# A change to a kernel

A Trainium2 kernel in raw Bass. Each change is traced through the code before it is run; then its result is given, and at the end why.

## The inputs

From the reference program:

~~~python
D_MODEL = 1024
BATCH = 1
SEQ = 1024
DEPTH = 1
DEC_BATCH = 1
DEC_SEQ = 32
PAST_LEN = 512
CHUNK = 64
EPS = 1e-6
GLA_HEADS = 4
GLA_DK = D_MODEL // 8
GLA_DV = D_MODEL // 4
GLA_LOWRANK = 16
GLA_TAU = 16.0
GLA_BLOCK = 16
DIFF_HEADS = 8
DIFF_HD = D_MODEL // (2 * DIFF_HEADS)
DIFF_VD = 2 * DIFF_HD
ROPE_THETA = 10000.0
Q_BLOCK = 128
PEER_HEADS = 8
PEER_NKEYS = 128
PEER_NEXPERTS = PEER_NKEYS * PEER_NKEYS
PEER_DKEY = 256
PEER_TOPK = 16
PEER_BLOCK = 256
GLA_QK_W = GLA_HEADS * GLA_DK
GLA_V_W = GLA_HEADS * GLA_DV
DIFF_QK_W = DIFF_HEADS * 2 * DIFF_HD
DIFF_V_W = DIFF_HEADS * DIFF_VD
IN_SIZES = (GLA_QK_W, GLA_QK_W, GLA_V_W, GLA_V_W, GLA_LOWRANK, DIFF_QK_W, DIFF_QK_W, DIFF_V_W, 2 * D_MODEL)
IN_WIDTH = 2 * GLA_QK_W + 2 * GLA_V_W + GLA_LOWRANK + 2 * DIFF_QK_W + DIFF_V_W + 2 * D_MODEL
kernel_name = 'hybrid_gla_diffattn_peer_stream_step'
F32 = jnp.float32
~~~

The reference program's inputs, by name, type and shape:

~~~text
x_prompt: float32 [1, 1024, 1024]
x_sample: float32 [1, 32, 1024]
c_prompt: float32 [1, 1024]
c_sample: float32 [1, 1024]
cache_k: float32 [1, 1, 512, 8, 128]
cache_v: float32 [1, 1, 512, 8, 128]
state_gla: float32 [1, 1, 4, 128, 256]
norm1_gain: float32 [1, 1024]
norm2_gain: float32 [1, 1024]
w_mod: float32 [1, 1024, 6144]
b_mod: float32 [1, 6144]
w_in: float32 [1, 1024, 8208]
w_alpha: float32 [1, 16, 512]
b_alpha: float32 [1, 512]
gla_gain: float32 [1, 256]
w_gla_out: float32 [1, 1024, 1024]
q_gain: float32 [1, 2, 64]
k_gain: float32 [1, 2, 64]
lam_q1: float32 [1, 64]
lam_k1: float32 [1, 64]
lam_q2: float32 [1, 64]
lam_k2: float32 [1, 64]
diff_gain: float32 [1, 128]
w_diff_out: float32 [1, 1024, 1024]
w_out: float32 [1, 1024, 1024]
w_pq: float32 [1, 1024, 2048]
sub_keys1: float32 [1, 128, 128]
sub_keys2: float32 [1, 128, 128]
peer_u: float32 [1, 16384, 1024]
peer_v: float32 [1, 16384, 1024]
~~~

## The kernel

This version passes the check below. Parts that the changes do not touch are left out, as marked.

~~~python
import concourse.bass as bass
from concourse import mybir
from contextlib import ExitStack
F32 = mybir.dt.float32
U32 = mybir.dt.uint32
ACT = mybir.ActivationFunctionType
ALU = mybir.AluOpType
AX = mybir.AxisListType
D = 1024
P = 128
KC = D // P
SEQ, DEC = 1024, 32
PAST = 512
NT = SEQ // P
# ... lines 15 to 17 left out
GH, GDK, GDV, GLR, GBLK = 4, 128, 256, 16, 16
GTAU = 16.0
DH, HD, VD = 8, 64, 128
LAM_INIT = 0.2
PH, NKEY, TOPK = 8, 128, 16
BANK = 512
GROUPS, GCOL = 3, TOK // 3
# ... lines 25 to 29 left out
def hold(eng, passed, sem, value):
    if isinstance(value, int) and value <= 0:
        return
    eng.wait_ge(sem, value)
    eng.sem_inc(passed, 1)
def modulation(nc, sem, d):
    CH, RING = 6 * D // BANK, 3
    with ExitStack() as ctx:
        def sb(name, shape, dt=F32):
            return ctx.enter_context(nc.sbuf_tensor(name, shape, dt))
# ... lines 40 to 45 left out
        acc = ctx.enter_context(nc.psum_tensor("mod_acc", [2, 4, BANK], F32))
# ... lines 47 to 70 left out
        def _(pe):
            pe.wait_ge(c_ready, 1)
            for c in range(CH):
# ... lines 74 to 76 left out
                for k in range(KC):
                    mm = nc.tensor.matmul(acc[:, c % 4, :], c_act[:, k, :], w[c % RING][:, k, :],
# ... lines 79 to 91 left out
def norm_in(nc, sem, d, hT):
    with ExitStack() as ctx:
        def sb(name, shape, dt=F32):
            return ctx.enter_context(nc.sbuf_tensor(name, shape, dt))
        ident = sb("n1_ident", [P, P])
# ... lines 97 to 103 left out
        squared, mean_ready, rstd_ready, scaled, h_ready, turned, placed, consts, passed = (
            sem("n1_" + n) for n in ("squared", "mean", "rstd", "scaled", "h", "turned", "placed", "consts", "passed"))
# ... lines 106 to 159 left out
def project(nc, sem, d, hT, qkT, laT):
    RING = 6
    U_T, U_L, U_A = 2 * GH * GROUPS, GROUPS, GH * GROUPS
    with ExitStack() as ctx:
        def sb(name, shape, dt=F32):
            return ctx.enter_context(nc.sbuf_tensor(name, shape, dt))
# ... lines 166 to 173 left out
        acc = [ctx.enter_context(nc.psum_tensor(f"pj_acc{i}", [P, BANK], F32)) for i in range(RING)]
# ... lines 175 to 178 left out
        made, freed, staged, passed = (sem("pj_" + n) for n in ("made", "freed", "staged", "passed"))
# ... lines 180 to 182 left out
        UN = U0 + U_A
# ... lines 184 to 218 left out
        def _(pe):
            with pe.Fori(0, GH) as r:
                for i in range(2):
                    hold(pe, passed, wt_in[i], r * 16 + 16)
                    for g in range(GROUPS):
                        u = i * GROUPS + g
                        hold(pe, passed, freed, r * RING + (u + 1))
                        for k in range(KC):
                            mm = nc.tensor.matmul(acc[u][:, 0:GCOL], wt[i][:, k, :], hT[:, k, g * GCOL:(g + 1) * GCOL],
# ... lines 228 to 230 left out
            for g in range(GROUPS):
                u = U_T + g
                pe.wait_ge(freed, u + 1)
                for k in range(KC):
                    mm = nc.tensor.matmul(acc[u % RING][0:GLR, 0:GCOL], wl[:, k, :], hT[:, k, g * GCOL:(g + 1) * GCOL],
# ... lines 236 to 245 left out
            with pe.Fori(0, 5) as r:
                for u in range(PAIR):
# ... lines 248 to 251 left out
                    for k in range(KC):
                        mm = nc.tensor.matmul(acc[(UN + u) % RING][:], hT[:, k, t * P:(t + 1) * P], wn[c][:, k, :],
# ... lines 254 to 309 left out
def gla(nc, sem, d, qkT, laT, oaT):
    NB = P // GBLK
    OFF = [GBLK * i * (i + 1) // 2 for i in range(NB + 1)]
    with ExitStack() as ctx:
        def sb(name, shape, dt=F32):
            return ctx.enter_context(nc.sbuf_tensor(name, shape, dt))
        def ps(name, shape):
            return ctx.enter_context(nc.psum_tensor(name, shape, F32))
        ident, causal, ones = sb("gl_ident", [P, P]), sb("gl_causal", [P, P]), sb("gl_ones", [P, P])
# ... lines 319 to 332 left out
        on = sb("gl_on", [P, GH * GDV])
# ... lines 334 to 342 left out
        def at(r, u, each, c):
            return r * (2 * each) + (u * each + c)
# ... lines 345 to 378 left out
        def _(act):
            act.wait_ge(consts, 6)
            def tile(r, u, n):
                nb = n // GBLK
                for h in range(GH):
# ... lines 384 to 387 left out
                    for i in range(nb):
                        e = nc.scalar.activation(e_key[:, h, OFF[i]:OFF[i + 1]], cum[:, h, 1:GBLK * (i + 1) + 1], ACT.Exp,
                                                 scale=-1.0, bias=cum[:, h, GBLK * i:GBLK * i + 1])
# ... lines 391 to 402 left out
        def _(dve):
# ... lines 404 to 406 left out
            def tile(r, u, n):
# ... lines 408 to 433 left out
                for h in range(GH):
                    nc.vector.scalar_tensor_tensor(s[:, h, :], s[:, h, :], e_cum[:, h, n - 1:n], p_kv[:, h, :],
                                                   ALU.mult, ALU.add).then_inc(state_ready, 1)
                hold(dve, passed, squared, at(r, u, GH, GH))
                nc.vector.tensor_scalar(mse[0:n, :], ms[0:n, :], EPS, None, ALU.add).then_inc(mean_ready, 1)
# ... lines 439 to 444 left out
                nc.vector.tensor_tensor(on[0:n, :], on[0:n, :], gate[u][0:n, :], ALU.mult).then_inc(gated, 1)
            over_tiles(dve, tile)
        @block.tensor
        def _(pe):
            pe.wait_ge(small_in, 64)
            pe.wait_ge(consts, 6)
            def tile(r, u, n):
                s = state[0 if n == P else 1]
                for h in range(GH):
                    hold(pe, passed, keyed, at(r, u, GH, h + 1))
                    for i in range(n // GBLK):
                        mm = nc.tensor.matmul(p_attn[0:n, h, i * GBLK:(i + 1) * GBLK], k_blk[:, h, i, 0:n],
                                              q_blk[:, h, i * GBLK:(i + 1) * GBLK], start=True, stop=True)
                    mm.then_inc(scored, 1)
                    nc.tensor.transpose(p_k[0:n, h, :], k_end[:, h, 0:n], ident[:]).then_inc(turned_k, 1)
# ... lines 460 to 473 left out
def rope(nc, sem, d):
    N = 2 * DH
    H = HD // 2
    with ExitStack() as ctx:
        def sb(name, shape, dt=F32):
            return ctx.enter_context(nc.sbuf_tensor(name, shape, dt))
        ident = sb("rp_ident", [P, P])
# ... lines 481 to 492 left out
        (small_in, consts, squared, summed, mean_ready, rstd_ready, normed, tabled, own_done, other_done, rotated,
         turned, placed, passed) = (sem("rp_" + n) for n in names.split())
# ... lines 495 to 500 left out
        def at(r, u, each, c):
            return r * (2 * each) + (u * each + c)
# ... lines 503 to 510 left out
        def _(sp):
            sp.dma_start(ident[:], d["ident"]).then_inc(small_in, 16)
# ... lines 513 to 523 left out
            sp.dma_start(d["v_sample"][0, 0].rearrange("t h v -> t (h v)"), z_v[SEQ:SEQ + DEC, :]).then_inc(v_out, 16)
# ... lines 525 to 542 left out
        def _(act):
            def place(r, u, j, cols, name):
                hold(act, passed, turned, at(r, u, 2, j + 3))
                hold(act, passed, t_out[j], at(r, u, 16, 0))
                nc.scalar.activation(tT[j][:], p_t[j][:], ACT.Copy).then_inc(placed, 1)
                hold(act, passed, placed, at(r, u, 2, j + 3))
                act.dma_start(d[name][:, :, cols].rearrange("h p t -> p h t"), tT[j][:]).then_inc(t_out[j], 16)
            def tile(r, u, n):
                hold(act, passed, x_in[u], r * 16 + 16)
                hold(act, passed, summed, at(r, u, 1, 1))
                nc.scalar.activation(sq[:], x[u][:], ACT.Square, scale=HD ** -0.5).then_inc(squared, 1)
# ... lines 554 to 557 left out
            for c in range(PAST // P):
# ... lines 559 to 562 left out
                nc.scalar.activation(tT[j][:], p_t[j][:], ACT.Copy).then_inc(placed, 1)
# ... lines 564 to 568 left out
        def _(dve):
            dve.wait_ge(small_in, 80)
            dve.sem_inc(normed, 2)
            dve.sem_inc(summed, 1)
            def halves(ap):
                return ap.rearrange("p (m e c) -> p m e c", m=2, e=2)
            def tile(r, u, n):
# ... lines 576 to 582 left out
                for a in range(2):
                    scale = (HD ** -0.5, 1.0)[a]
# ... lines 585 to 592 left out
                nc.vector.tensor_reduce(ms[:], sq[:].rearrange("p a (g c) -> p (a g) c", c=HD), AX.X, ALU.add).then_inc(summed, 1)
                hold(dve, passed, summed, at(r, u, 1, 2))
                nc.vector.tensor_scalar(mse[:], ms[:], EPS, None, ALU.add).then_inc(mean_ready, 1)
                hold(dve, passed, rstd_ready, at(r, u, 1, 1))
                nc.vector.tensor_tensor(xn[:].rearrange("p a (g c) -> p (a g) c", c=HD), x[u][:].rearrange("p a (g c) -> p (a g) c", c=HD),
                                        rstd[:].unsqueeze(2).to_broadcast([P, 2 * N, HD]), ALU.mult).then_inc(normed, 1)
# ... lines 599 to 612 left out
                nc.vector.tensor_tensor(y[:], xa[:], xb[:], ALU.add).then_inc(rotated, 1)
            dve.sem_inc(other_done, 1)
            dve.sem_inc(turned, 2)
            dve.sem_inc(placed, 2)
# ... lines 617 to 635 left out
def attend(nc, sem, d, obT):
# ... lines 637 to 645 left out
    NU = len(UNITS)
    GRP = [(i, g) for i, (_, _, tiles, _) in enumerate(UNITS) for g in range(0, len(tiles), 4)]
    NG = len(GRP)
    assert NG % 2 == 0
    with ExitStack() as ctx:
        def sb(name, shape, dt=F32):
            return ctx.enter_context(nc.sbuf_tensor(name, shape, dt))
        def ps(name, shape):
            return ctx.enter_context(nc.psum_tensor(name, shape, F32))
        ident = sb("at_ident", [P, P])
# ... lines 656 to 674 left out
        (small_in, consts, lam_a, lam_b, lam_c, masked, recips, ratios, mixed, turned, copied, applied, out_made, out_read,
         squared, summed, mean_ready, rstd_ready, normed, gained, head_turned, head_placed, passed) = (
            sem("at_" + n) for n in names.split())
# ... lines 678 to 680 left out
        def at(r, u, each, c):
            return r * (2 * each) + (u * each + c)
        @block.sync
        def _(sp):
            sp.dma_start(ident[:], d["ident"]).then_inc(small_in, 16)
# ... lines 686 to 688 left out
            with sp.Fori(0, DH // 2) as r:
                for u in range(2):
                    hold(sp, passed, head_placed, at(r, u, 1, 1))
                    sp.dma_start(q[u][:], d["qT"][bass.ds(r * 2 + u, 1)].rearrange("o p t -> (o p) t")).then_inc(h_in[u], 16)
                    sp.dma_start(k[u][:], d["kT"][bass.ds(r * 2 + u, 1)].rearrange("o p t -> (o p) t")).then_inc(h_in[u], 16)
# ... lines 694 to 708 left out
        def _(pe):
            pe.wait_ge(small_in, 96)
            def scores(r, u, i):
                qc, n, _, chunks = UNITS[i]
                for m in range(2):
                    hold(pe, passed, exped[m], at(r, u, NU, i + 1))
                    rows = slice(m * HD, (m + 1) * HD)
                    for kc, c, w in chunks:
                        mm = nc.tensor.matmul(p_s[m][0:n, c:c + w], q[u][rows, qc:qc + n], k[u][rows, kc:kc + w],
                                              start=True, stop=True)
                    mm.then_inc(scored[m], 1)
            def apply(r, u, i):
# ... lines 721 to 723 left out
                for G in groups:
                    b, first = G % 2, GRP[G][1]
# ... lines 726 to 730 left out
                for G in groups:
                    b, first = G % 2, GRP[G][1]
                    hold(pe, passed, copied, at(r, u, NG, 2 + G + 1))
                    for j, (_, vt, w) in enumerate(tiles[first:first + 4]):
                        mm = nc.tensor.matmul(p_o[(u * NU + i) % 2][0:n, 0:VD], mixT[b][0:w, j, 0:n], v[u][0:w, vt, :],
                                              start=(first + j == 0), stop=(first + j == len(tiles) - 1))
                    mm.then_inc(applied, 1)
# ... lines 738 to 753 left out
        def _(act):
            act.wait_ge(lam_a, 3)
            nc.scalar.activation(lame[:], lams[:], ACT.Exp).then_inc(lam_b, 1)
            for m in range(2):
                act.sem_inc(exped[m], 1)
            act.sem_inc(copied, 2)
            act.sem_inc(head_placed, 2)
# ... lines 761 to 767 left out
            def copies(r, u, i):
                n = UNITS[i][1]
                for G, (a, first) in enumerate(GRP):
                    if a == i:
# ... lines 772 to 775 left out
                        nc.scalar.activation(mixT[G % 2][0:w, 0:len(part), 0:n], p_t[G % 2][0:w, 0:len(part), 0:n],
                                             ACT.Copy).then_inc(copied, 1)
            with act.Fori(0, DH // 2) as r:
                for u in range(2):
# ... lines 780 to 785 left out
                    nc.scalar.activation(sq[:], out[u][:], ACT.Square, scale=VD ** -0.5).then_inc(squared, 1)
                    hold(act, passed, head_turned, at(r, u, 1, 1))
                    nc.scalar.activation(obT[:, bass.ds(r * (2 * TOK) + u * TOK, SEQ)], p_s[0][:], ACT.Copy)
                    nc.scalar.activation(obT[:, bass.ds(r * (2 * TOK) + (u * TOK + SEQ), P)], p_s[1][:, 0:P],
                                         ACT.Copy).then_inc(head_placed, 1)
        @block.vector
        def _(dve):
            dve.wait_ge(small_in, 96)
            dve.sem_inc(applied, 2)
            dve.sem_inc(out_read, 2)
            lv = lamv[:].rearrange("p (a b) c -> p a b c", b=2)
            nc.vector.tensor_tensor(lamp[:], lv[:, :, 0, :], lv[:, :, 1, :], ALU.mult).then_inc(lam_a, 1)
            dve.wait_ge(lam_a, 1)
            nc.vector.tensor_reduce(lams[:], lamp[:], AX.X, ALU.add).then_inc(lam_a, 1)
            nc.vector.tensor_scalar(gain[:], gain[:], 1.0 - LAM_INIT, None, ALU.mult).then_inc(lam_a, 1)
# ... lines 801 to 803 left out
            nc.vector.tensor_scalar(nlam[:], nlam[:], -LAM_INIT, None, ALU.add).then_inc(lam_c, 1)
# ... lines 805 to 818 left out
            def combine(r, u, i):
# ... lines 820 to 824 left out
                nc.vector.scalar_tensor_tensor(ratio[0:n, b:b + 1], recip[0:n, b, 1:2], nlam[0:n, :], total[0:n, b, 0:1],
                                               ALU.mult, ALU.mult).then_inc(ratios, 1)
                hold(dve, passed, ratios, at(r, u, NU, i + 1))
                nc.vector.scalar_tensor_tensor(mix[0:n, 0:nk], prob[1][0:n, 0:nk], ratio[0:n, b:b + 1], prob[0][0:n, 0:nk],
                                               ALU.mult, ALU.add).then_inc(mixed, 1)
            def read_out(r, u, i):
                n, b = UNITS[i][1], (u * NU + i) % 2
                G = max(G for G, (a, _) in enumerate(GRP) if a == i)
                hold(dve, passed, applied, at(r, u, NG, 2 + G + 1))
                nc.vector.tensor_scalar(out[u][0:n, i, :], p_o[b][0:n, 0:VD], recip[0:n, b, 0:1], None,
                                        ALU.mult).then_inc(out_read, 1)
            with dve.Fori(0, DH // 2) as r:
                for u in range(2):
# ... lines 838 to 844 left out
                    nc.vector.tensor_reduce(ms[:], sq[:], AX.X, ALU.add).then_inc(summed, 1)
                    hold(dve, passed, summed, at(r, u, 1, 1))
                    nc.vector.tensor_scalar(mse[:], ms[:], EPS, None, ALU.add).then_inc(mean_ready, 1)
                    hold(dve, passed, rstd_ready, at(r, u, 1, 1))
                    nc.vector.tensor_tensor(sq[:], out[u][:], rstd[:].unsqueeze(2).to_broadcast([P, TILES, VD]),
                                            ALU.mult).then_inc(normed, 1)
                    hold(dve, passed, normed, at(r, u, 1, 1))
                    nc.vector.tensor_tensor(sq[:], sq[:], gain[:].unsqueeze(1).to_broadcast([P, TILES, VD]),
                                            ALU.mult).then_inc(gained, 1)
def merge(nc, sem, d, hT, oaT, obT):
    UNIT = 2 * GROUPS
    with ExitStack() as ctx:
        def sb(name, shape, dt=F32):
            return ctx.enter_context(nc.sbuf_tensor(name, shape, dt))
# ... lines 859 to 863 left out
        made_g, made, gated, multiplied, summed, passed = (sem("mg_" + n) for n in ("made_g", "made", "gated", "multiplied", "summed", "passed"))
# ... lines 865 to 877 left out
        def _(pe):
            with pe.Fori(0, KC // 2) as r:
                for i in range(2):
                    hold(pe, passed, w_in[i], r * 64 + 64)
                    for g in range(GROUPS):
# ... lines 883 to 885 left out
                        for n, src in enumerate((hT, hT, oaT, obT3)):
                            for k in range(KC):
                                mm = nc.tensor.matmul(p[b][n][:, 0:GCOL], w[i][n][:, k, :], src[:, k, cols],
                                                      start=(k == 0), stop=(k == KC - 1))
                            if n == 1:
                                mm.then_inc(made_g, 1)
                        mm.then_inc(made, 1)
# ... lines 893 to 903 left out
        def _(dve):
            dve.sem_inc(multiplied, 2)
            dve.sem_inc(summed, UNIT + 1 - GROUPS)
            def unit(r, u):
# ... lines 908 to 916 left out
                nc.vector.tensor_tensor(m[i][:, g * GCOL:(g + 1) * GCOL], prod[b][:, 0, :], prod[b][:, 1, :],
                                        ALU.add).then_inc(summed, 1)
# ... lines 919 to 924 left out
        def _(pool):
            with pool.Fori(0, KC // 2) as r:
                for i in range(2):
                    hold(pool, passed, summed, r * UNIT + (UNIT + 1 - GROUPS + (i + 1) * GROUPS))
                    nc.gpsimd.dma_start(d["mT"][bass.ds(r * 2 + i, 1)].rearrange("o p t -> (o p) t"), m[i][:]).then_inc(m_out[i], 16)
            for i in range(2):
                pool.wait_ge(m_out[i], 16 * KC // 2)
def mix_out(nc, sem, d, h2T):
    with ExitStack() as ctx:
        def sb(name, shape, dt=F32):
            return ctx.enter_context(nc.sbuf_tensor(name, shape, dt))
        ident, w = sb("mo_ident", [P, P]), sb("mo_w", [P, KC, D])
# ... lines 937 to 943 left out
        p_m = [ctx.enter_context(nc.psum_tensor(f"mo_pm{b}", [P, D], F32)) for b in range(2)]
        p_t = ctx.enter_context(nc.psum_tensor("mo_pt", [P, KC, P], F32))
        names = "small_in consts made scaled added squared mean rstd normed shifted turned placed passed"
        (small_in, consts, made, scaled, added, squared, mean_ready, rstd_ready, normed, shifted, turned, placed,
         passed) = (sem("mo_" + n) for n in names.split())
# ... lines 949 to 951 left out
        def at(r, u, each, c):
            return r * (2 * each) + (u * each + c)
# ... lines 954 to 963 left out
        def _(sp):
            sp.dma_start(w[:], d["w_out"][0].rearrange("(k p) n -> p k n", p=P)).then_inc(small_in, 16)
            sp.dma_start(ident[:], d["ident"]).then_inc(small_in, 16)
# ... lines 967 to 969 left out
            def tile(r, u, s):
                hold(sp, passed, added, at(r, u, 1, -1))
                sp.dma_start(mt[u][:], d["mT"][:, :, cols(r, u)].rearrange("k p t -> p k t")).then_inc(t_in[u], 16)
                if s:
                    sp.wait_ge(consts, 3)
                    sp.dma_start(x[u][0:DEC, :], d["x_sample"][0]).then_inc(t_in[u], 16)
# ... lines 976 to 979 left out
        def _(pool):
# ... lines 981 to 990 left out
            with pool.Fori(1, NT // 2) as r:
# ... lines 992 to 998 left out
        def _(pe):
            pe.wait_ge(small_in, 64)
            def tile(r, u, s):
                hold(pe, passed, t_in[u], r * 32 + 32)
                hold(pe, passed, scaled, at(r, u, 1, -1))
                for c in range(2):
                    for k in range(KC):
                        mm = nc.tensor.matmul(p_m[u][:, c * BANK:(c + 1) * BANK], mt[u][:, k, :], w[:, k, c * BANK:(c + 1) * BANK],
                                              start=(k == 0), stop=(k == KC - 1))
                mm.then_inc(made, 1)
            def turn(r, u, s):
                hold(pe, passed, shifted, at(r, u, 1, 1))
                hold(pe, passed, placed, at(r, u, 1, 0))
                for k in range(KC):
                    tr = nc.tensor.transpose(p_t[:, k, :], h2[u][:, k * P:(k + 1) * P], ident[:])
# ... lines 1014 to 1017 left out
            with pe.Fori(1, NT // 2) as r:
# ... lines 1019 to 1026 left out
        def _(act):
            def tile(r, u, s):
                hold(act, passed, added, at(r, u, 1, 1))
                nc.scalar.activation(sq[:], x1[u][:], ACT.Square, scale=D ** -0.5, accum_out=ms[:]).then_inc(squared, 1)
                hold(act, passed, turned, at(r, u, 1, 1))
                nc.scalar.activation(h2T[:, :, cols(r, u)], p_t[:], ACT.Copy).then_inc(placed, 1)
            over_tiles(act, tile)
        @block.vector
        def _(dve):
            dve.wait_ge(small_in, 64)
            def tile(r, u, s):
                hold(dve, passed, t_in[u], r * 32 + 32)
                hold(dve, passed, made, at(r, u, 1, 1))
                nc.vector.tensor_tensor(xm[:], p_m[u][:], rows[:, s, 0, :], ALU.mult).then_inc(scaled, 1)
                hold(dve, passed, scaled, at(r, u, 1, 1))
                hold(dve, passed, x1_out[u], r * 32)
                nc.vector.tensor_tensor(x1[u][:], xm[:], x[u][:], ALU.add).then_inc(added, 1)
                hold(dve, passed, squared, at(r, u, 1, 1))
                nc.vector.tensor_scalar(mse[:], ms[:], EPS, None, ALU.add).then_inc(mean_ready, 1)
                hold(dve, passed, rstd_ready, at(r, u, 1, 1))
                nc.vector.scalar_tensor_tensor(xs[:], x1[u][:], rstd[:], rows[:, s, 2, :], ALU.mult, ALU.mult).then_inc(normed, 1)
                hold(dve, passed, normed, at(r, u, 1, 1))
                hold(dve, passed, turned, at(r, u, 1, -1))
                nc.vector.tensor_tensor(h2[u][:], xs[:], rows[:, s, 1, :], ALU.add).then_inc(shifted, 1)
            over_tiles(dve, tile)
def keys(nc, sem, d, h2T):
    UNIT = 2 * GROUPS
    with ExitStack() as ctx:
        def sb(name, shape, dt=F32):
            return ctx.enter_context(nc.sbuf_tensor(name, shape, dt))
        ident = sb("ky_ident", [P, P])
# ... lines 1058 to 1061 left out
        p_q = [ctx.enter_context(nc.psum_tensor(f"ky_pq{g}", [P, BANK], F32)) for g in range(GROUPS)]
        p_s = [ctx.enter_context(nc.psum_tensor(f"ky_ps{g}", [P, GROUPS, NKEY], F32)) for g in range(TILES // 3)]
        small_in, turned, made, copied, scored, placed, passed = (
            sem("ky_" + n) for n in ("small_in", "turned", "made", "copied", "scored", "placed", "passed"))
# ... lines 1066 to 1069 left out
        def _(sp):
            sp.dma_start(ident[:], d["ident"]).then_inc(small_in, 16)
            for n, s in enumerate(("sub_keys1", "sub_keys2")):
                sp.dma_start(sub[:, n, :], d[s][0]).then_inc(small_in, 16)
            with sp.Fori(0, PH) as r:
                for i in range(2):
                    hold(sp, passed, copied, r * UNIT + (i + 1) * GROUPS)
                    sp.dma_start(w[i][:], d["w_pq"][0, :, bass.ds(r * (2 * P) + i * P, P)].rearrange("(k p) n -> p k n", p=P)).then_inc(w_in[i], 16)
        @block.tensor
        def _(pe):
            pe.wait_ge(small_in, 48)
            for n in range(2):
                tr = nc.tensor.transpose(p_s[0][:, n, :], sub[:, n, :], ident[:])
            tr.then_inc(turned, 1)
            pe.wait_ge(turned, 2)
            with pe.Fori(0, PH) as r:
                for i in range(2):
                    hold(pe, passed, w_in[i], r * 16 + 16)
                    for g in range(GROUPS):
                        hold(pe, passed, copied, r * UNIT + (UNIT - GROUPS + i * GROUPS + g + 1))
                        for k in range(KC):
                            mm = nc.tensor.matmul(p_q[g][:, 0:GCOL], w[i][:, k, :], h2T[:, k, g * GCOL:(g + 1) * GCOL],
                                                  start=(k == 0), stop=(k == KC - 1))
                        mm.then_inc(made, 1)
                for i in range(2):
                    hold(pe, passed, copied, r * UNIT + (UNIT + (i + 1) * GROUPS))
                    for g in range(GROUPS):
                        hold(pe, passed, placed, r * UNIT + (i * GROUPS + g + 1))
                        for t in range(GROUPS):
                            c = (g * GROUPS + t) * P
                            mm = nc.tensor.matmul(p_s[g][:, t, :], qc[i][:, c:c + P], subT[:, i, :], start=True, stop=True)
                        mm.then_inc(scored, 1)
        @block.scalar
        def _(act):
            act.sem_inc(copied, UNIT)
            with act.Fori(0, PH) as r:
                for i in range(2):
                    hold(act, passed, scored, r * UNIT + (i + 1) * GROUPS)
                    for g in range(GROUPS):
                        hold(act, passed, made, r * UNIT + (i * GROUPS + g + 1))
                        nc.scalar.activation(qc[i][:, g * GCOL:(g + 1) * GCOL], p_q[g][:, 0:GCOL], ACT.Copy).then_inc(copied, 1)
        @block.vector
        def _(dve):
            dve.sem_inc(placed, GROUPS)
            dve.sem_inc(scored, UNIT)
# ... lines 1115 to 1123 left out
            with dve.Fori(1, PH) as r:
                round_(r)
        @block.gpsimd
        def _(pool):
            with pool.Fori(0, PH) as r:
                for i in range(2):
                    hold(pool, passed, placed, r * UNIT + (GROUPS + (i + 1) * GROUPS))
                    dst = d["scores"].rearrange("t j n -> t (j n)")[:, bass.ds(r * (2 * NKEY) + i * NKEY, NKEY)]
                    nc.gpsimd.dma_start(dst.rearrange("(t p) n -> p t n", p=P), sc[i][:]).then_inc(s_out[i], 16)
            for i in range(2):
                pool.wait_ge(s_out[i], 16 * PH)
def retrieve(nc, sem, d):
    SLOTS = PH * TOPK
# ... lines 1137 to 1142 stand in the diff
        ident = sb("rt_ident", [P, P])
        zero = sb("rt_zero", [P, BANK])
        iota = sb("rt_iota", [P, TOPK])
        gate2 = sb("rt_gate2", [P, 2, D])
        sc, sc2 = sb("rt_sc", [P, 2 * PH, NKEY]), sb("rt_sc2", [P, 2 * PH, NKEY])
        val, ind, indf = sb("rt_val", [P, 2 * PH, TOPK]), sb("rt_ind", [P, 2 * PH, TOPK], U32), sb("rt_indf", [P, 2 * PH, TOPK])
        cand, cand2 = sb("rt_cand", [P, PH, TOPK * TOPK]), sb("rt_cand2", [P, PH, TOPK * TOPK])
        best, pos = sb("rt_best", [P, PH, TOPK]), sb("rt_pos", [P, PH, TOPK], U32)
        part, partf = sb("rt_part", [P, 2, SLOTS], U32), sb("rt_partf", [P, 2, SLOTS])
        pick = [sb(f"rt_pick{i}", [P, SLOTS, TOPK]) for i in range(2)]
        chosen = sb("rt_chosen", [P, 2, SLOTS])
        idxf = sb("rt_idxf", [P, SLOTS])
        idx = [sb(f"rt_idx{u}", [P, SLOTS], U32) for u in range(2)]
        win = [sb(f"rt_win{w}", [P, W], U32) for w in range(2)]
        below, e, esum, erec = sb("rt_below", [P, PH, TOPK]), sb("rt_e", [P, PH, TOPK]), sb("rt_esum", [P, PH]), sb("rt_erec", [P, PH])
        prob = [sb(f"rt_prob{u}", [P, SLOTS]) for u in range(2)]
        dot, act_dot = sb("rt_dot", [P, SLOTS]), sb("rt_act_dot", [P, SLOTS])
        weight = sb("rt_weight", [P, SLOTS])
# ... lines 1161 to 1173 stand in the diff
        block = ctx.enter_context(nc.Block())
        def at(r, u, each, c):
            return r * (2 * each) + (u * each + c)
        def over_tiles(eng, tile):
            with eng.Fori(0, NT // 2) as r:
                for u in range(2):
                    tile(r, u, P)
            tile(NT // 2, 0, DEC)
        @block.sync
        def _(sp):
            sp.dma_start(ident[:], d["ident"]).then_inc(small_in, 16)
            sp.dma_start(iota[:], d["iota"].to_broadcast([P, TOPK])).then_inc(small_in, 16)
            for s in range(2):
                sp.dma_start(gate2[:, s, :], d["mod"][s:s + 1, GT2 * D:].to_broadcast([P, D])).then_inc(small_in, 16)
            def load(r, u, n):
                rows = bass.ds(r * (2 * P) + u * P, P)
                hold(sp, passed, sc_used, at(r, u, 1, 1))
                sp.dma_start(sc[:], d["scores"][rows]).then_inc(sc_in, 16)
                hold(sp, passed, y_ready, at(r, u, 1, 1))
                sp.dma_start(h2[u % 2][:], d["h2"][rows]).then_inc(rows_in[u % 2], 16)
                sp.dma_start(x1[u % 2][:], d["x1"][rows]).then_inc(rows_in[u % 2], 16)
            def store(r, u, n):
                hold(sp, passed, y_ready, at(r, u, 1, 3))
                dst = d["y_prompt"][0, bass.ds(r * (2 * P) + u * P, P)] if n == P else d["y_sample"][0]
# ... lines 1198 to 1200 left out
            with sp.Fori(0, NT // 2 - 1) as r:
# ... lines 1202 to 1205 left out
            load(NT // 2, 0, DEC)
            store(NT // 2 - 1, 1, P)
            store(NT // 2, 0, DEC)
# ... lines 1209 to 1211 left out
        def _(pool):
            nc.gpsimd.memset(zero[:], 0.0).then_inc(consts, 1)
            def fetch(r, u, n, table, first_dot, first_add, phase):
                with pool.Fori(0, ROUNDS) as q:
                    for w in range(2):
                        hold(pool, passed, dotted, first_dot(q, w))
                        hold(pool, passed, added, first_add(q, w))
                        nc.gpsimd.tensor_copy(win[w][0:n, :], idx[u][0:n, bass.ds(q * RING + w * W, W)]).then_inc(windowed, 1)
                        hold(pool, passed, windowed, at(r, u, 4 * ROUNDS, phase * 2 * ROUNDS + w + 1) + q * 2)
                        for b in range(W):
                            s = w * W + b
                            nc.gpsimd.indirect_dma_start(ring[s][0:n, :], None, table,
                                                         bass.IndirectOffsetOnAxis(ap=win[w][0:n, b:b + 1], axis=0)).then_inc(slot_in[s], 16)
            def tile(r, u, n):
                hold(pool, passed, idx_ready, at(r, u, 1, 1))
                fetch(r, u, n, d["peer_u"][0],
                      lambda q, w: at(r, u, SLOTS, W * (w + 1)) + q * RING,
                      lambda q, w: at(r, u, SLOTS, W * (w + 1)), 0)
                fetch(r, u, n, d["peer_v"][0],
                      lambda q, w: at(r, u, SLOTS, SLOTS + W * (w + 1)),
                      lambda q, w: at(r, u, SLOTS, W * (w + 1)) + q * RING, 1)
            over_tiles(pool, tile)
        @block.scalar
        def _(act):
            def softmax_exp(r, u):
                hold(act, passed, shifted, at(r, u, 1, 1))
                nc.scalar.activation(e[:], below[:], ACT.Exp).then_inc(exped, 1)
            def tile(r, u, n):
# ... lines 1240 to 1252 stand in the diff
        @block.tensor
        def _(pe):
            pe.wait_ge(consts, 1)
            pe.wait_ge(small_in, 64)
            def edge(n, first):
                for c in range(D // BANK):
                    mm = nc.tensor.matmul(ffn[0:n, c * BANK:(c + 1) * BANK], zero[0:n, 0:n], zero[0:n, :],
                                          start=first, stop=not first)
                return mm
# ... lines 1262 to 1275 stand in the diff
        def _(dve):
            dve.wait_ge(small_in, 64)
            dve.sem_inc(sc_used, 1)
            dve.sem_inc(y_ready, 2)
# ... lines 1280 to 1285 stand in the diff
                def settle(ins):
                    done[0] += 1
                    ins.then_inc(step, 1)
                    hold(dve, passed, step, at(r, u, STEPS, done[0]))
                hold(dve, passed, sc_in, at(r, u, 16, 16))
                maps, heads = range(2 * PH), range(PH)
                def top16(rows, values, spare, top, where):
                    for j in rows:
                        m = nc.vector.max(top[:, j, 0:8], values[:, j, :])
                    settle(m)
                    for j in rows:
                        nc.vector.max_index(where[:, j, 0:8], top[:, j, 0:8], values[:, j, :])
# ... lines 1298 to 1306 left out
                dve.sem_inc(sc_used, 1)
                pair = val[:].rearrange("p (h e) k -> p h e k", e=2)
                nc.vector.tensor_copy(indf[:], ind[:])
                settle(nc.vector.tensor_tensor(cand[:].rearrange("p h (i j) -> p h i j", j=TOPK),
                                               pair[:, :, 0, :].unsqueeze(3).to_broadcast([P, PH, TOPK, TOPK]),
                                               pair[:, :, 1, :].unsqueeze(2).to_broadcast([P, PH, TOPK, TOPK]), ALU.add))
# ... lines 1313 to 1318 left out
                for i in range(2):
                    eq = nc.vector.tensor_tensor(pick[i][:], partf[:, i, :].unsqueeze(2).to_broadcast([P, SLOTS, TOPK]),
                                                 iota[:].unsqueeze(1).to_broadcast([P, SLOTS, TOPK]), ALU.is_equal)
                settle(eq)
                lists = indf[:].rearrange("p (h e) k -> p h e k", e=2)
                for i in range(2):
                    grid = pick[i][:].rearrange("p (h k) i -> p h k i", h=PH)
                    mu = nc.vector.tensor_tensor(grid, grid, lists[:, :, i, :].unsqueeze(2).to_broadcast([P, PH, TOPK, TOPK]), ALU.mult)
                settle(mu)
                for i in range(2):
                    re = nc.vector.tensor_reduce(chosen[:, i, :], pick[i][:], AX.X, ALU.add)
                settle(re)
                settle(nc.vector.scalar_tensor_tensor(idxf[:], chosen[:, 0, :], float(NKEY), chosen[:, 1, :], ALU.mult, ALU.add))
                nc.vector.tensor_copy(idx[u % 2][:], idxf[:]).then_inc(idx_ready, 1)
                hold(dve, passed, exped, at(r, u, 1, 1))
                settle(nc.vector.tensor_reduce(esum[:], e[:], AX.X, ALU.add))
                settle(nc.vector.reciprocal(erec[:], esum[:]))
                nc.vector.tensor_tensor(prob[u % 2][:].rearrange("p (h k) -> p h k", h=PH), e[:],
                                        erec[:].unsqueeze(2).to_broadcast([P, PH, TOPK]), ALU.mult).then_inc(step, 1)
                assert done[0] + 1 == STEPS, done
            def dots(r, u, n):
                hold(dve, passed, rows_in[u % 2], r * 32 + (32 + 32 * (u // 2)))
                with dve.Fori(0, ROUNDS) as q:
                    for s in range(RING):
                        hold(dve, passed, slot_in[s], at(r, u, 32 * ROUNDS, 16) + q * 16)
                        nc.vector.scalar_tensor_tensor(ring[s][0:n, :], ring[s][0:n, :], 1.0, h2[u % 2][0:n, :], ALU.mult, ALU.mult,
                                                       accum_out=dot[0:n, bass.ds(q * RING + s, 1)]).then_inc(dotted, 1)
            def weigh(r, u, n):
# ... lines 1347 to 1362 stand in the diff
            dots(0, 0, P)
            for u in range(2):
                turn(0, u, P, P)
            with dve.Fori(1, NT // 2 - 1) as r:
                for u in range(2):
                    turn(r, u, P, P)
# ... lines 1369 to 1374 stand in the diff
def trunk(nc, d):
    for name, shape in SCRATCH.items():
        if name not in d:
            d[name] = nc.dram_tensor(name, shape, F32, kind="Internal").ap()
    def stage(build, *args):
        with ExitStack() as ctx:
            used = []
            def sem(name, software_dma=False):
                if software_dma:
                    return nc.alloc_semaphore(name)
                used.append(ctx.enter_context(nc.semaphore(name)))
                return used[-1]
# ... lines 1387 to 1393 left out
    with ExitStack() as outer:
        hT = outer.enter_context(nc.sbuf_tensor("hT", [P, KC, TOK], F32))
# ... lines 1396 to 1406 left out
    with ExitStack() as outer:
        h2T = outer.enter_context(nc.sbuf_tensor("h2T", [P, KC, TOK], F32))
# ... lines 1409 to 1411 left out
def _inputs(inputs):
    import numpy as np
    out = {k: np.ascontiguousarray(v) for k, v in inputs.items()}
    out["ident"] = np.eye(P, dtype=np.float32)
# ... lines 1416 to 1423 left out
_OUTS = [("y_prompt", (1, SEQ, D)), ("y_sample", (1, DEC, D)),
         ("k_prompt", (1, 1, SEQ, DH, 2 * HD)), ("v_prompt", (1, 1, SEQ, DH, VD)), ("gla_prompt", (1, 1, GH, GDK, GDV)),
         ("k_sample", (1, 1, DEC, DH, 2 * HD)), ("v_sample", (1, 1, DEC, DH, VD)), ("gla_sample", (1, 1, GH, GDK, GDV))]
# ... lines 1427 to 1439 left out
~~~

## The check

Each version is built for the chip and then run in the instruction-level simulator with its race detector on. The run must end, and the outputs must be finite and agree with the reference within bounds. A version can fail by a data race, a semaphore race, a deadlock, NaN or inf, wrong values, a read of memory that it has not written, or a refusal by the build. The simulator fills memory that was never written with NaN and refuses most reads of bytes that still belong to an earlier tile.

## Change 1, to the kernel above

~~~diff
--- before.py
+++ after.py
@@ -1137,6 +1137,10 @@
     W, RING = 8, 16
     ROUNDS = SLOTS // RING
     FAR = -3.0e38
+    SHARE = (1, 5, 9, 13)
+    SEGMENTS = [(0, 2, True), (2, 3, False), (5, 3, True)]
+    ON_DVE = sum(n * len(SHARE) for _, n, shared in SEGMENTS if shared)
+    ON_PE = SLOTS - ON_DVE
     with ExitStack() as ctx:
         def sb(name, shape, dt=F32):
             return ctx.enter_context(nc.sbuf_tensor(name, shape, dt))
@@ -1161,13 +1165,14 @@
         h2 = [sb(f"rt_h2{u}", [P, D]) for u in range(2)]
         x1 = [sb(f"rt_x1{u}", [P, D]) for u in range(2)]
         y = [sb(f"rt_y{u}", [P, D]) for u in range(2)]
+        acc = sb("rt_acc", [P, D])
         ring = [sb(f"rt_ring{b}", [P, D]) for b in range(RING)]
         diag = [sb(f"rt_diag{b}", [P, P]) for b in range(W)]
         ffn = ctx.enter_context(nc.psum_tensor("rt_ffn", [P, D], F32))
         names = ("small_in consts sc_in sc_used step idx_ready shifted exped dotted gelued weighted diag_ready added "
-                 "summed_v ffn_read y_ready windowed passed")
+                 "ffn_done ffn_read y_ready windowed cleared shared_add gated2 passed")
         (small_in, consts, sc_in, sc_used, step, idx_ready, shifted, exped, dotted, gelued, weighted, diag_ready, added,
-         ffn_done, ffn_read, y_ready, windowed, passed) = (sem("rt_" + n) for n in names.split())
+         ffn_done, ffn_read, y_ready, windowed, cleared, shared_add, gated2, passed) = (sem("rt_" + n) for n in names.split())
         rows_in = [sem(f"rt_rows_in{u}") for u in range(2)]
         slot_in = [sem(f"rt_slot_in{b}", True) for b in range(RING)]
         y_out = [sem(f"rt_y_out{u}") for u in range(2)]
@@ -1240,13 +1245,16 @@
                 hold(act, passed, dotted, at(r, u, SLOTS, RING + SLOTS))
                 nc.scalar.activation(act_dot[0:n, :], dot[0:n, :], ACT.Gelu).then_inc(gelued, 1)
                 hold(act, passed, weighted, at(r, u, 1, 1))
-                with act.Fori(0, ROUNDS) as q:
-                    for s in range(RING):
-                        hold(act, passed, added, at(r, u, SLOTS, RING + s + 1 - W) + q * RING)
-                        nc.scalar.activation(diag[s % W][0:n, 0:n], ident[0:n, 0:n], ACT.Copy,
-                                             scale=weight[0:n, bass.ds(q * RING + s, 1)]).then_inc(diag_ready, 1)
-                if n == P:
-                    softmax_exp(r, u + 1)
+                for first, rounds, shared in SEGMENTS:
+                    with act.Fori(0, rounds) as q:
+                        for s in range(RING):
+                            if shared and s in SHARE:
+                                continue
+                            hold(act, passed, added, at(r, u, SLOTS, (first + 1) * RING + s + 1 - W) + q * RING)
+                            nc.scalar.activation(diag[s % W][0:n, 0:n], ident[0:n, 0:n], ACT.Copy,
+                                                 scale=weight[0:n, bass.ds(q * RING + (first * RING + s), 1)]).then_inc(diag_ready, 1)
+                    if n == P and first == SEGMENTS[1][0]:
+                        softmax_exp(r, u + 1)
             act.wait_ge(small_in, 64)
             softmax_exp(0, 0)
             over_tiles(act, tile)
@@ -1262,14 +1270,26 @@
             def tile(r, u, n):
                 hold(pe, passed, ffn_read, at(r, u, 1, 1))
                 edge(n, True)
-                with pe.Fori(0, ROUNDS) as q:
-                    for s in range(RING):
-                        hold(pe, passed, diag_ready, at(r, u, SLOTS, s + 1) + q * RING)
-                        hold(pe, passed, slot_in[s], at(r, u, 32 * ROUNDS, 16 * ROUNDS + 16) + q * 16)
-                        for c in range(D // BANK):
-                            mm = nc.tensor.matmul(ffn[0:n, c * BANK:(c + 1) * BANK], diag[s % W][0:n, 0:n],
-                                                  ring[s][0:n, c * BANK:(c + 1) * BANK], start=False, stop=False)
-                        mm.then_inc(added, 1)
+                diags, shares = 0, 0
+                for first, rounds, shared in SEGMENTS:
+                    each = RING - len(SHARE) if shared else RING
+                    with pe.Fori(0, rounds) as q:
+                        mine = 0
+                        for s in range(RING):
+                            if not (shared and s in SHARE):
+                                mine += 1
+                                hold(pe, passed, diag_ready, at(r, u, ON_PE, diags + mine) + q * each)
+                                hold(pe, passed, slot_in[s], at(r, u, 32 * ROUNDS, 16 * (ROUNDS + first) + 16) + q * 16)
+                                theirs = 0
+                                if shared and s % W == W - 1:
+                                    theirs = sum(s - W < x <= s for x in SHARE)
+                                    hold(pe, passed, shared_add, at(r, u, ON_DVE, 1 + shares + sum(x <= s for x in SHARE)) + q * len(SHARE))
+                                for c in range(D // BANK):
+                                    mm = nc.tensor.matmul(ffn[0:n, c * BANK:(c + 1) * BANK], diag[s % W][0:n, 0:n],
+                                                          ring[s][0:n, c * BANK:(c + 1) * BANK], start=False, stop=False)
+                                mm.then_inc(added, 1 + theirs)
+                    diags += rounds * each
+                    shares += rounds * len(SHARE) if shared else 0
                 edge(n, False).then_inc(ffn_done, 1)
             over_tiles(pe, tile)
         @block.vector
@@ -1280,6 +1300,7 @@
             dve.sem_inc(dotted, RING)
             dve.sem_inc(added, RING)
             dve.sem_inc(ffn_read, 1)
+            dve.sem_inc(shared_add, 1)
             STEPS = 18
             def select(r, u):
                 done = [0]
@@ -1347,16 +1368,32 @@
                 hold(dve, passed, gelued, at(r, u, 1, 1))
                 hold(dve, passed, step, at(r, u, STEPS, STEPS))
                 nc.vector.tensor_tensor(weight[0:n, :], act_dot[0:n, :], prob[u % 2][0:n, :], ALU.mult).then_inc(weighted, 1)
+                nc.vector.memset(acc[:], 0.0).then_inc(cleared, 1)
+                hold(dve, passed, cleared, at(r, u, 1, 1))
+                hold(dve, passed, weighted, at(r, u, 1, 1))
+            def share(r, u, n, segment):
+                first, rounds, _ = SEGMENTS[segment]
+                before = sum(k * len(SHARE) for _, k, shared in SEGMENTS[:segment] if shared)
+                with dve.Fori(0, rounds) as q:
+                    for i, s in enumerate(SHARE):
+                        hold(dve, passed, slot_in[s], at(r, u, 32 * ROUNDS, 16 * (ROUNDS + first) + 16) + q * 16)
+                        hold(dve, passed, shared_add, at(r, u, ON_DVE, before + i + 1) + q * len(SHARE))
+                        nc.vector.scalar_tensor_tensor(acc[0:n, :], ring[s][0:n, :], weight[0:n, bass.ds(q * RING + (first * RING + s), 1)],
+                                                       acc[0:n, :], ALU.mult, ALU.add).then_inc(shared_add, 1)
             def finish(r, u, n):
                 b = u % 2
                 hold(dve, passed, ffn_done, at(r, u, 1, 1))
                 hold(dve, passed, y_out[b], r * 16 + 16 * (u // 2))
-                nc.vector.tensor_tensor(y[b][0:n, :], ffn[0:n, :], gate2[0:n, 0 if n == P else 1, :], ALU.mult).then_inc(ffn_read, 1)
+                nc.vector.tensor_tensor(y[b][0:n, :], ffn[0:n, :], acc[0:n, :], ALU.add).then_inc(ffn_read, 1)
                 hold(dve, passed, ffn_read, at(r, u, 1, 2))
+                nc.vector.tensor_tensor(y[b][0:n, :], y[b][0:n, :], gate2[0:n, 0 if n == P else 1, :], ALU.mult).then_inc(gated2, 1)
+                hold(dve, passed, gated2, at(r, u, 1, 1))
                 nc.vector.tensor_tensor(y[b][0:n, :], y[b][0:n, :], x1[b][0:n, :], ALU.add).then_inc(y_ready, 1)
             def turn(r, u, n, after):
                 weigh(r, u, n)
+                share(r, u, n, 0)
                 select(r, u + 1)
+                share(r, u, n, 2)
                 dots(r, u + 1, after)
                 finish(r, u, n)
             select(0, 0)
@@ -1369,6 +1406,8 @@
             turn(NT // 2 - 1, 0, P, P)
             turn(NT // 2 - 1, 1, P, DEC)
             weigh(NT // 2, 0, DEC)
+            share(NT // 2, 0, DEC, 0)
+            share(NT // 2, 0, DEC, 2)
             finish(NT // 2, 0, DEC)
 SCRATCH = {"mod": (2, 6 * D), "z": (TOK, 5 * D), "qT": (DH, P, TOK), "kT": (DH, P, TOK + PAST), "mT": (KC, P, TOK), "x1": (TOK, D), "h2": (TOK, D),
            "scores": (TOK, 2 * PH, NKEY)}
~~~

### Trace

1. The diff, in order.
   - Constants: with SLOTS=128, RING=16 and ROUNDS=8, `SHARE` has 4 entries. Segments are rounds 0-1 (shared), 2-4 (plain) and 5-7 (shared). ON_DVE=(2+3)*4=20, ON_PE=108.
   - Allocation: SBUF `acc` [128,1024]; semaphores `cleared`, `shared_add`, `gated2`; `summed_v` renamed in the name string.
   - ScalarE: diag loop split by segment; `softmax_exp` moved after the middle segment.
   - TensorE: shared slots skipped; waits on `shared_add` at s=7 and 15; `added` incremented by 1+theirs.
   - VectorE: initial `shared_add` 1; memset and waits in `weigh`; new `share`; `finish` adds `acc`; `turn` and the last tile call `share`.

2. Names and space. The string and the tuple both run `added, ffn_done, ffn_read, y_ready, windowed, cleared, shared_add, gated2, passed`. Bytes per partition:
   - ident, zero, iota, gate2: 10816
   - sc, sc2: 16384
   - val, ind, indf: 3072
   - cand pair: 16384
   - best, pos: 1024
   - part, partf: 2048
   - pick: 16384
   - chosen, idxf, idx, win: 2624
   - below, e, esum, erec: 1088
   - prob, dot, act_dot, weight: 2560
   - h2, x1, y: 24576
   - acc: 4096
   - ring: 65536
   - diag: 4096

   The sum is 170688. Whether `h2T` (8*1152*4=36864) is still live is in left-out lines. Even then the total is 207552, against about 208 KiB usable by the Trainium skill's page "SBUF — State Buffer". It fits either way.

3. Does `diag_ready` still balance? ScalarE makes 12 per shared round and 16 per plain round: 24+48+36=108=ON_PE. TensorE waits `at(r, u, ON_PE, diags + mine) + q * each`. Tile 0: first wait 1; round 1 starts at 13; segment 1 starts at 25; segment 2 starts at 73; the last wait is 72+12+24=108. Tile 1 starts at 109. The counts match.

4. `added` per shared round. Slots 0,2,3,4,6 give 1 to 5; slot 7 adds 1+2, giving 8. Slots 8,10,11,12,14 give 9 to 13; slot 15 adds 3, giving 16. So a tile gives 128, and the half-round marks 8 and 16 are exact. At any moment the count is no higher than the number of slots passed. Hence a wait for s+1-W means slot s-W has completed if TensorE owns it. Columns 1 and 5 of `diag` are unused in shared rounds, since 9 and 13 are shared too. At the crossing to round 2, slots 1 and 5 need 16*2+1+1-8=26 and 30 (plus the initial 16). Their last diag users, if any, are plain rounds of the previous tile, long finished.

5. Can this lag lock ScalarE and TensorE? Worst places: diag 14 needs count 7, thus slot 7's matmul. Slot 7's diag needs only the previous round complete. Diag 15 needs 8, the same matmul. Next round's slot 0 needs 9, reached by slot 8, and slot 6 needs 15, reached by slot 15, whose diag needed only 8. Every wait points backwards, so there is no cycle among the diags.

6. `shared_add` values. It starts at 1. VectorE waits `before + i + 1 + 4q`: tile 0 waits 1,2,3,4, then 5..8, segment 2 starts at 9, and the last wait is 20, bringing the count to 21. Tile 1 starts at 21. TensorE at s=7, q=0 waits 1+0+2=3, at s=15 waits 5; in segment 2, with shares=8, the last wait is 1+8+4+8=21. These are exact completions. Each read-modify-write of `acc` also waits for the one before it, which the page "VectorE: DVE Perf Modes" requires, since its DRAIN does not order a same-engine read after write.

7. Could the pool refill a ring slot while VectorE still reads it? Peer_v round q, w=0 waits `added` ≥ 128T+8+16q; with the initial 16 that is half 0 of round q-1. That increment is on slot 7's last matmul, issued after the wait for VectorE's slots 1 and 5. For w=1 the mark is slot 15, after 9 and 13. The next tile's peer_u waits 128T+8 and 128T+16 use the same marks. Refill follows the shared reads.

8. Is the gathered data present for VectorE? It waits `slot_in[s]` ≥ 256T+16*(8+first)+16+16q. For tile 0, round 0 that is 144: eight peer_u gathers (128) plus the first peer_v. Round 7 gives 16*13+16+32=256. TensorE no longer waits on this semaphore in shared rounds. The next increment to it still follows VectorE's wait, through `shared_add` and `added`, so two gathers never share the count in flight.

9. `weight` and `acc`. `weigh` writes weight, then memset and waits `cleared` and `weighted` at T+1, before `share` reads either. The next `weigh` overwrites weight after `finish`, which waited `ffn_done`; TensorE used all diags by then, and its 21 wait covers the VectorE reads. The next memset of `acc` follows `hold(dve, passed, ffn_read, at(r, u, 1, 2))`, after the last reader. The DEC tile uses rows 0:32 of the fully cleared `acc`.

10. Cross-engine deadlock, tile T. VectorE segment 0 needs gathers of rounds 0 and 1. Round 1 needs adds of round 0, which need round-0 diags (after `weighted`) and round-0 shares, which come first. VectorE then enters `select(T+1)` and waits `exped`. ScalarE reaches `softmax_exp` after the round 2-4 diags, which need TensorE and pool only. `shifted` comes from `select`. Then `exped` frees `select`, and VectorE does segment 2 while ScalarE makes its diags. TensorE may stall in round 5 until then, holding nothing that `select` needs. The printed loads for T+1 wait on `y_ready` of T-1, already given. `dots(T+1)` follows segment 2, and its gathers follow peer_v of T. For tile 8 the condition n == P skips the exp, and no `select` is called. No cycle appears.

11. Did moving exp expose `e` or `below`? The exp for T+1 waits `shifted` T+1, issued by a `select` that starts after `select(T)` and `weigh(T)`, the latter waiting the full `step` count. The readers of `e` were finished.

12. `finish`. ffn is PSUM and `acc` SBUF: one PSUM input, legal. `ffn_done` implies shared_add reached 21+20T, so the last `acc` write is complete. y is written, waited (`ffn_read` T+2 with initial 1), gated, waited (`gated2` T+1), and added to x1. The result (PE sum + acc)*gate2 + x1 equals the old one apart from rounding. All 128 slots are covered: 108+20.

13. Operands. `scalar_tensor_tensor` takes ring, a [n,1] fp32 scalar and acc, all starting at partition 0, so no quadrant mismatch. The index `q*16 + first*16 + s` peaks at 32+80+13=125. TensorE's `then_inc(added, 3)` is less usual: "Trainium Kernel Development and Optimization" says compute semaphores increment by 1. It does not say whether an encoding refuses 3; the printed lines of the passing kernel attach only 1 to engine work, with larger amounts through `sem_inc`. This remains open as a build risk, with no refusing line visible.

14. Weighing: no race, cycle or bad value was found. The riskiest new access is VectorE's read of `ring[s]` against the pool's refill. It is closed by TensorE's `hold(pe, passed, shared_add, ...)` before the matmul that carries `1 + theirs`. The increment of 3 is the main residual doubt. The forecast is a pass.

Verdict before the run: it passes the check (chance of passing: 87 in 100).

### Result

The version passed the check.

## Why change 1 passed

A near version failed with a semaphore race:

~~~text
SemaphoreRace: PE (I-9265) increments semaphore 117:rt_added from 22 to 24 and is not ordered after Activation (I-7672)'s wait for it >= 17, which can be met by PE (I-9204) (incremented it to 17) and also by this update: on hardware the wait may pass after either.
~~~

From that version to this one:

~~~diff
--- before.py
+++ after.py
@@ -1281,12 +1281,12 @@
                                 hold(pe, passed, diag_ready, at(r, u, ON_PE, diags + mine) + q * each)
                                 hold(pe, passed, slot_in[s], at(r, u, 32 * ROUNDS, 16 * (ROUNDS + first) + 16) + q * 16)
+                                theirs = 0
+                                if shared and s % W == W - 1:
+                                    theirs = sum(s - W < x <= s for x in SHARE)
+                                    hold(pe, passed, shared_add, at(r, u, ON_DVE, 1 + shares + sum(x <= s for x in SHARE)) + q * len(SHARE))
                                 for c in range(D // BANK):
                                     mm = nc.tensor.matmul(ffn[0:n, c * BANK:(c + 1) * BANK], diag[s % W][0:n, 0:n],
                                                           ring[s][0:n, c * BANK:(c + 1) * BANK], start=False, stop=False)
-                                mm.then_inc(added, 1)
-                            if shared and s % W == W - 1:
-                                k = sum(x <= s for x in SHARE)
-                                hold(pe, passed, shared_add, at(r, u, ON_DVE, 1 + shares + k) + q * len(SHARE))
-                                pe.sem_inc(added, sum(s - W < x <= s for x in SHARE))
+                                mm.then_inc(added, 1 + theirs)
                     diags += rounds * each
                     shares += rounds * len(SHARE) if shared else 0
~~~

The place most easily broken is the credit for slots that VectorE takes. ScalarE, before it rewrites `diag[0]` for slot 8, waits for `added` ≥ 16+8+1-8 = 17, which must mean that slot 0's matmul is done.

In the near version slots 0, 2, 3, 4, 6 and 7 raise `added` from 16 to 22, and then `pe.sem_inc(added, ...)` adds 2. That is the message's 22 to 24. The increment stood behind a wait on `shared_add`, which VectorE alone can meet, and behind nothing that waits for the matmuls. The Trainium skill's page "PSUM — Partial Sum Buffer" says a sequencer-only increment can fire while earlier matmuls are in flight. It could thus lift 16 to 18 and free `diag[0]` too early. The early landing itself is not run; the message reports only that the wait can be met by either update.

Here `mm.then_inc(added, 1 + theirs)` puts the credit on slot 7's last matmul, after the `shared_add` wait. The page "TensorE: Matmul & The Clock Gate" says matmuls start and complete in program order, so 24 cannot precede 17. The rule comes from those pages, and the message agrees. The same line also protects VectorE's ring reads from the pool's refill, since the wait precedes the matmul.

The trace in hindsight. The forecast was right. Steps 4, 6 and 7 decided it: the marks 8 and 16, the `shared_add` waits 3 and 5, and the credit "on slot 7's last matmul". Step 4 took "slot s-W has completed" from the count without stating that matmuls complete in program order, and never asked why the credit could not be a separate increment. Step 13's doubt about an increment of 3 is settled for the build and the simulator, not for the chip. Step 2 left open whether `h2T` is live, since those lines are left out, and counted that the tensors fit either way; the build found room.

To carry over. When one engine credits another's work on a semaphore that its own matmuls also raise, check that the credit comes after the wait for that work and rides on a matmul, or is otherwise ordered after the increments that a waiter counts or after the waiter's wait. A separate `sem_inc` can be counted before the matmuls ahead of it are done.
